# Ordering of the vector engine's running sums over the hidden tiles, which read PSUM directly, in the FFN of the gated-conv/pool macaron step

A Trainium2 kernel in raw Bass, reviewed for correctness before it was run.

## The reference

~~~python
import jax, jax.numpy as jnp
from jax import lax
import numpy as np
D_MODEL = 1024
BATCH = 1
SEQ = 512
DEPTH = 1
DEC_BATCH = 8
DEC_SEQ = 1
PAST_LEN = 4096
PAGE_SIZE = 128
D_CONV = D_MODEL
D_POOL = D_MODEL // 2
N_POOL_GROUPS = 4
POOL_GROUP = D_POOL // N_POOL_GROUPS
POOL_OUT_GROUP = D_MODEL // N_POOL_GROUPS
POOL_WINDOWS = (2, 4, 8, 16)
POOL_STATE = max(POOL_WINDOWS) - 1
CONV_WIDTH = 3
D_FF = ((8 * D_MODEL // 3 + 127) // 128) * 128
ALPHA = (2.0 * DEPTH) ** 0.25
BETA = (8.0 * DEPTH) ** -0.25
LN_EPS = 1e-5
SPLITS = [D_CONV, 2 * D_CONV, 3 * D_CONV, 3 * D_CONV + D_POOL, 3 * D_CONV + D_POOL + D_MODEL]
D_IN = 3 * D_CONV + D_POOL + 2 * D_MODEL
kernel_name = "gated_conv_pool_macaron_deepnorm_step"
def layer_norm(x, g, b):
    xf = x.astype(jnp.float32)
    mu = jnp.mean(xf, axis=-1, keepdims=True)
    var = jnp.mean(jnp.square(xf - mu), axis=-1, keepdims=True)
    y = (xf - mu) * lax.rsqrt(var + LN_EPS)
    return (y * g.astype(jnp.float32) + b.astype(jnp.float32)).astype(x.dtype)
def swiglu(x, wg, wu, wd):
    hid = jax.nn.silu(jnp.einsum('btd,df->btf', x, wg)) * jnp.einsum('btd,df->btf', x, wu)
    return jnp.einsum('btf,fd->btd', hid, wd)
def short_conv(u_ext, conv_w, t_new):
    out = conv_w[0] * u_ext[:, 0:t_new]
    for k in range(1, CONV_WIDTH):
        out = out + conv_w[k] * u_ext[:, k:k + t_new]
    return out
def multiscale_pool(p_ext, pos0, t_new):
    pf = p_ext.astype(jnp.float32)
    bsz = pf.shape[0]
    cs = jnp.concatenate([jnp.zeros((bsz, 1, D_POOL), jnp.float32), jnp.cumsum(pf, axis=1)], axis=1)
    pos = pos0 + jnp.arange(t_new)
    outs = []
    for g, w in enumerate(POOL_WINDOWS):
        sl = slice(g * POOL_GROUP, (g + 1) * POOL_GROUP)
        hi = cs[:, POOL_STATE + 1:POOL_STATE + 1 + t_new, sl]
        lo = cs[:, POOL_STATE + 1 - w:POOL_STATE + 1 - w + t_new, sl]
        cnt = jnp.minimum(pos + 1, w).astype(jnp.float32)[None, :, None]
        outs.append((hi - lo) / cnt)
    mean = jnp.concatenate(outs, axis=-1)
    return (mean - pf[:, POOL_STATE:]).astype(p_ext.dtype)
def hybrid_layer(x, conv_state, pool_state, pos0, ln1_g, ln1_b, ffn1_wg, ffn1_wu, ffn1_wd,
                 w_in, conv_w, pool_w, pool_scale, w_out, ln2_g, ln2_b,
                 ffn2_wg, ffn2_wu, ffn2_wd, ln3_g, ln3_b):
    bsz, t_new, _ = x.shape
    x = layer_norm(ALPHA * x + 0.5 * swiglu(x, ffn1_wg, ffn1_wu, ffn1_wd), ln1_g, ln1_b)
    z = jnp.einsum('btd,de->bte', x, w_in)
    c_g, b_g, h, p, g_a, g_p = jnp.split(z, SPLITS, axis=-1)
    u = c_g * h
    u_ext = jnp.concatenate([conv_state.astype(u.dtype), u], axis=1)
    y_a = b_g * short_conv(u_ext, conv_w, t_new)
    p_ext = jnp.concatenate([pool_state.astype(p.dtype), p], axis=1)
    q = multiscale_pool(p_ext, pos0, t_new)
    y_p = jnp.einsum('btgc,gce->btge', q.reshape(bsz, t_new, N_POOL_GROUPS, POOL_GROUP), pool_w)
    y_p = y_p.reshape(bsz, t_new, D_MODEL) * pool_scale
    m = jax.nn.sigmoid(g_a) * y_a + jax.nn.sigmoid(g_p) * y_p
    x = layer_norm(ALPHA * x + jnp.einsum('btd,de->bte', m, w_out), ln2_g, ln2_b)
    x = layer_norm(ALPHA * x + 0.5 * swiglu(x, ffn2_wg, ffn2_wu, ffn2_wd), ln3_g, ln3_b)
    return x, u_ext[:, -(CONV_WIDTH - 1):], p_ext[:, -POOL_STATE:]
def setup_inputs(seed: int = 0) -> dict:
    key = jax.random.key(seed)
    ks = jax.random.split(key, 24)
    f32 = jnp.float32
    nrm = lambda k, shape, s: jax.random.normal(k, shape, f32) * s
    L = DEPTH
    return {
        "x_prompt": nrm(ks[0], (BATCH, SEQ, D_MODEL), 1.0),
        "x_sample": nrm(ks[1], (DEC_BATCH, DEC_SEQ, D_MODEL), 1.0),
        "state_conv": nrm(ks[2], (L, DEC_BATCH, CONV_WIDTH - 1, D_CONV), 1.0),
        "state_pool": nrm(ks[3], (L, DEC_BATCH, POOL_STATE, D_POOL), 1.0),
        "ln1_g": 1.0 + nrm(ks[4], (L, D_MODEL), 0.02),
        "ln1_b": nrm(ks[5], (L, D_MODEL), 0.02),
        "ffn1_wg": nrm(ks[6], (L, D_MODEL, D_FF), D_MODEL ** -0.5),
        "ffn1_wu": nrm(ks[7], (L, D_MODEL, D_FF), D_MODEL ** -0.5),
        "ffn1_wd": nrm(ks[8], (L, D_FF, D_MODEL), BETA * D_FF ** -0.5),
        "w_in": nrm(ks[9], (L, D_MODEL, D_IN), D_MODEL ** -0.5),
        "conv_w": nrm(ks[10], (L, CONV_WIDTH, D_CONV), CONV_WIDTH ** -0.5),
        "pool_w": nrm(ks[11], (L, N_POOL_GROUPS, POOL_GROUP, POOL_OUT_GROUP), POOL_GROUP ** -0.5),
        "pool_scale": 1.0 + nrm(ks[12], (L, D_MODEL), 0.02),
        "w_out": nrm(ks[13], (L, D_MODEL, D_MODEL), BETA * D_MODEL ** -0.5),
        "ln2_g": 1.0 + nrm(ks[14], (L, D_MODEL), 0.02),
        "ln2_b": nrm(ks[15], (L, D_MODEL), 0.02),
        "ffn2_wg": nrm(ks[16], (L, D_MODEL, D_FF), D_MODEL ** -0.5),
        "ffn2_wu": nrm(ks[17], (L, D_MODEL, D_FF), D_MODEL ** -0.5),
        "ffn2_wd": nrm(ks[18], (L, D_FF, D_MODEL), BETA * D_FF ** -0.5),
        "ln3_g": 1.0 + nrm(ks[19], (L, D_MODEL), 0.02),
        "ln3_b": nrm(ks[20], (L, D_MODEL), 0.02),
    }
def reference(x_prompt, x_sample, state_conv, state_pool, ln1_g, ln1_b, ffn1_wg, ffn1_wu, ffn1_wd,
              w_in, conv_w, pool_w, pool_scale, w_out, ln2_g, ln2_b,
              ffn2_wg, ffn2_wu, ffn2_wd, ln3_g, ln3_b):
    bp = x_prompt.shape[0]
    yp, ys = x_prompt, x_sample
    conv_p, pool_p, conv_s, pool_s = [], [], [], []
    for l in range(DEPTH):
        w = (ln1_g[l], ln1_b[l], ffn1_wg[l], ffn1_wu[l], ffn1_wd[l], w_in[l], conv_w[l], pool_w[l],
             pool_scale[l], w_out[l], ln2_g[l], ln2_b[l], ffn2_wg[l], ffn2_wu[l], ffn2_wd[l],
             ln3_g[l], ln3_b[l])
        zc = jnp.zeros((bp, CONV_WIDTH - 1, D_CONV), yp.dtype)
        zp = jnp.zeros((bp, POOL_STATE, D_POOL), yp.dtype)
        yp, cp, pp = hybrid_layer(yp, zc, zp, 0, *w)
        ys, cs_, ps_ = hybrid_layer(ys, state_conv[l], state_pool[l], PAST_LEN, *w)
        conv_p.append(cp); pool_p.append(pp); conv_s.append(cs_); pool_s.append(ps_)
    return (yp, ys, jnp.stack(conv_p), jnp.stack(pool_p), jnp.stack(conv_s), jnp.stack(pool_s))
_drawn_inputs = setup_inputs
def setup_inputs(seed=0):
    import zlib
    import numpy as np
    out = dict(_drawn_inputs(seed))
    spreads = {}
    factors = {'pool_scale': 8.0, 'ln2_g': 2.842, 'ln2_b': 2.844, 'ln3_g': 2.834, 'ln3_b': 2.948}
    for name, (base, spread) in spreads.items():
        noise = np.random.default_rng([zlib.crc32(name.encode()), seed]).standard_normal(out[name].shape)
        drawn = base * np.exp(spread * noise) if base else spread * noise
        out[name] = __import__('jax').numpy.asarray(drawn.astype(out[name].dtype))
    for name, factor in factors.items():
        out[name] = (out[name] * factor).astype(out[name].dtype)
    return out
~~~

## The kernel before

This version failed with a data race:

~~~text
RaceCondition: Single-core race (core 0)
READ(ps) without proper synchronization with prior op WRITE(ps) which is DVE instruction #71, but this READ is only synchronized with DVE instructions through #68.
Prior Instruction I-3245 : DVE TensorTensor wait:S[q_taken]>=2 out=[dt.float32@ps_set+1024:[[4096, 128], [512, 2], [1, 260]]] in=[dt.float32@temps_set:[[1820, 128], [1, 520]], dt.float32@ps_set+1024:[[4096, 128], [512, 2], [1, 260]]] op=AluOpType.mult  update:S[hid_made1]++1
Current Instruction I-3247 : DVE TensorTensor wait:S[hid_round1]>=3 out=[dt.float32@mid32_set+260:[[3120, 128], [1, 260]]] in=[dt.float32@even32_set+260:[[520, 128], [1, 260]], dt.float32@ps_set+1536:[[4096, 128], [1, 260]]] op=AluOpType.subtract  update:S[mid_step1]++1
~~~

Parts that the change does not touch are left out, as marked.

~~~python
from contextlib import ExitStack
import concourse.bass as bass
from concourse import mybir
ALU = mybir.AluOpType
ACT = mybir.ActivationFunctionType
AX_X = mybir.AxisListType.X
F32 = mybir.dt.float32
F32R = mybir.dt.float32r
P = 128
LN_EPS = 1e-5
POOL_WINDOWS = (2, 4, 8, 16)
BLOCKS = 8
SLOTS = 14
class Signal:
    def __init__(self, sem):
        self.sem, self.n = sem, 0
    def on(self, ins):
        ins.then_inc(self.sem, 1)
        self.n += 1
        return self.n
def build(nc, x_prompt, x_sample, state_conv, state_pool, ln1_g, ln1_b, ffn1_wg, ffn1_wu, ffn1_wd,
          w_in, conv_w, pool_w, pool_scale, w_out, ln2_g, ln2_b, ffn2_wg, ffn2_wu, ffn2_wd,
          ln3_g, ln3_b, y_prompt, y_sample, conv_prompt, pool_prompt, conv_sample, pool_sample):
    depth, D, FF = ffn1_wg.shape
    T = x_prompt.shape[1]
    NS = x_sample.shape[0] * x_sample.shape[1]
    PS = state_pool.shape[2]
    CS = state_conv.shape[2]
    assert depth == 1 and x_prompt.shape[0] == 1 and x_sample.shape[1] == 1
    ALPHA = (2.0 * depth) ** 0.25
    N = T + NS
    H = N // 2
    HB = T - H
    K = D // P
    HK = K // 2
    KF = FF // P
    G = len(POOL_WINDOWS)
    TT = T // P
    assert K == BLOCKS and KF == 22 and K == 2 * G and N % 4 == 0 and H <= 512
    GROUPS = (8, 6, 8)
    GROUP_AT = [sum(GROUPS[:g]) for g in range(len(GROUPS))]
    LAST_GROUP = len(GROUPS) - 1
    assert sum(GROUPS) == KF and LAST_GROUP == 2 and max(GROUPS[:-1]) == 2 * HK and not any(g % 2 for g in GROUPS)
    UNITS = [None]
# ... lines 45 to 49 left out
    NU = len(UNITS) - 1
    LAST_UP = KF - 1
    assert NU % 2 == 0 and UNITS[NU] == ("up", LAST_UP)
    DOWN_PAIR = (3, 0, 1, 3)
    CLOSING = [4, 4, 4]
    EARLY = [K - c for c in CLOSING]
    BETWEEN = [{"offset": (0,), 2: (1,), 3: (2,), K // 2: (3,)}] * 3
    ROW_BANK = (4, 6, 0, 2, 4)
    ROWS_A = H // P
    TURNED_LEFT = TT + 1
    assert D == 1024 and TT - ROWS_A == 2
    KEEP_WARM = 12
    WARM_UP = 16
    HQ = H // 4
    assert H % 4 == 0 and HQ <= P
    with ExitStack() as ctx:
        def sb(name, shape, dt=F32):
            return ctx.enter_context(nc.sbuf_tensor(name, shape, dt))
        def sem(name):
            return ctx.enter_context(nc.semaphore(name))
        def phase(*tensors):
            with ExitStack() as over:
                return [over.enter_context(nc.sbuf_tensor(name, shape, dt)) for name, shape, dt in tensors]
# ... lines 73 to 111 left out
        HID_AT = 8 * HK * H
        MID_LO_AT = HID_AT + 2 * (HK + 1) * H + 4 * HK * H + 3 * HK * H
# ... lines 114 to 116 left out
        LATE_AT = HID_AT + 2 * (HK + 1) * H
# ... lines 118 to 123 left out
        OPENED = 4 * K * P
        HID_LO_AT = HID_AT + 12 * N
        EARLY_HID = 2 * N
# ... lines 127 to 136 left out
        WP = 16 + T
        TAILS = -(-K * (CS + NS) // 8) * 8 + -(-G * (PS + NS) // 8) * 8 + D + G * P
# ... lines 139 to 157 left out
        ps = ctx.enter_context(nc.psum_tensor("ps", [P, 8, 512], F32))
# ... lines 159 to 209 left out
        class Ffn:
            def __init__(self, n):
                self.gate_on = sem(f"gate_on{n}")
                self.on1 = sem(f"on1_{n}")
                self.on2 = sem(f"on2_{n}")
                self.hid_made = sem(f"hid_made{n}")
                self.hid_round = sem(f"hid_round{n}")
                self.hid_ready = sem(f"hid_ready{n}")
# ... lines 218 to 293 left out
        SET = ({"B11": 0, "B21": 1, "B22": 2, "T1": 3, "T3": 4, "T2": 5, "T4": 6},
               {"T4": 7, "B11": 8, "B21": 9, "B22": 10, "T1": 11, "T3": 12, "T2": 13})
        FOR = {"B11": "P1", "B21": "P2", "B22": "Q3", "T1": "Q5", "T3": "P7", "T2": "P6", "T4": "Q4"}
        RING, FIRST, MIXED, SECOND, LAST = ((wh, wl, raw), (first_hi, first_lo, first_raw), (mixed_hi, mixed_lo, mixed_raw),
# ... lines 298 to 340 left out
        DOWN_AT = (8, 10, 12, 2, 0, 4, 6, 8)
        MIX_AT = (2, 10, 12, 0, 4, 6, 8)
        OUT_AT = (12, 6, 8, 10, 0, 4, 2)
# ... lines 344 to 361 left out
        HI, LO, RAW = 0, 1, 2
# ... lines 363 to 374 left out
        MID_NO = {}
# ... lines 376 to 378 left out
        MIDS = [MID_NO[GROUP_AT[g] + GROUPS[g] - 1] for g in range(LAST_GROUP)]
# ... lines 380 to 386 left out
        C_AT, B_AT, H_AT, P_AT = 0, K, 2 * K, 3 * K
        GA_AT, GP_AT = P_AT + G, P_AT + G + K
# ... lines 389 to 544 left out
        def _(act):
# ... lines 546 to 595 left out
            def ffn_steps(n):
# ... lines 597 to 600 left out
                def hid_up(f, pair):
                    act.wait_ge(s.hid_made, f + 1)
                    if f == 0:
                        act.wait_ge(w_used, number[n, "open", 3])
# ... lines 605 to 707 left out
                square_halves(0, range(CLOSING[n]))
                nc.scalar.activation(warm[:], ones_mean[:, 0:1], ACT.Sqrt)
                for h in range(2):
                    act.wait_ge(s.chain, 8 * h + 4)
                    nc.scalar.activation(root[:], variance[:], ACT.Sqrt).then_inc(s.rooted, 1)
                    if h == 0:
                        square_halves(1, BETWEEN[n].get("offset", ()))
                    elif last:
                        row_copies_of(0)
                    act.wait_ge(s.spread, 2 * h + 1)
                    copy(offset[:], bank(1, h)).then_inc(s.offset, 1)
                    if last and h == 1:
                        row_copies_of(1)
                    for kk in range(K // 2):
                        if h == 0 and kk + 1 < K // 2:
                            square_halves(1, BETWEEN[n].get(kk + 1, ()))
                        act.wait_ge(s.scaled, 4 * h + kk + 1)
                        for k in (2 * kk, 2 * kk + 1):
                            b = par[:, (2 * n + 1) * K + k:(2 * n + 1) * K + k + 1]
                            v = half(x32[:, k, :], h)
                            ins = nc.scalar.activation(v, v, ACT.Identity, bias=b)
                        ins.then_inc(s.biased, 1)
                        if not last:
                            act.wait_ge(s.biased, 4 * h + kk + 1)
                            copy(pair_tiles(xh, kk, h), pair_tiles(x32, kk, h)).then_inc(s.round, 1)
                    if h == 0:
                        square_halves(1, BETWEEN[n].get(K // 2, ()))
                if not last:
                    nc.scalar.activation(warm[:], ones_mean[:, 0:1], ACT.Sigmoid if n == 0 else ACT.Silu)
            ffn_steps(0)
            norm_steps(0)
            round_chunk(("mix", 4))
            round_chunk(("mix", 5))
            def reused(used, times):
                if times:
                    act.wait_ge(used, times)
            def mix_group(g):
                def next_chunk(j):
                    c = g * 12 + j + 6
                    round_chunk(("mix", c) if c < 12 * G else ("out", c - 12 * G))
                def copy_c(j, at):
                    act.wait_ge(w_used, number["mix", g * 12 + at])
                    reused(u_made, g * 2 + j)
                    copy(two(csb[:]), pair_of(1 if j == 0 else 0)).then_inc(c_copied, 1)
                def gates(j, at):
                    act.wait_ge(w_used, number["mix", g * 12 + at])
                    reused(a_gated, g * 2 + j)
                    nc.scalar.activation(two(sga[:]), pair_of(2 if j == 0 else 3), ACT.Sigmoid).then_inc(sga_made, 1)
                    next_chunk(at)
                    act.wait_ge(w_used, number["mix", g * 12 + at + 1])
                    reused(p_gated, g * 2 + j)
                    nc.scalar.activation(two(sgp[:]), pair_of(3 if j == 0 else 1), ACT.Sigmoid).then_inc(sgp_made, 1)
                    next_chunk(at + 1)
                    act.wait_ge(m_made, g * 2 + (j + 1))
                    copy(mh[:, g * 2 + j, :], ymix[:]).then_inc(m_round, 1)
                next_chunk(0)
                act.wait_ge(q_made, g + 1)
                copy(qh[:], q32[:]).then_inc(q_round, 1)
                copy_c(0, 1)
                next_chunk(1)
                next_chunk(2)
                next_chunk(3)
                act.wait_ge(w_used, number["mix", g * 12 + 4])
                reused(p_gated, g * 2)
                for j in range(2):
                    copy(two(yp[:, j, :]), pair_of(j)).then_inc(yp_copied, 1)
                next_chunk(4)
                gates(0, 5)
                copy_c(1, 7)
                next_chunk(7)
                next_chunk(8)
                next_chunk(9)
                gates(1, 10)
            for g in range(G):
                mix_group(g)
            round_chunk(("out", 6))
            round_chunk(("out", 7))
            for t in range(EARLY[1]):
                square_tile(1, t)
                round_chunk((1, "open", t))
                if t == 2:
                    act.wait_ge(tails_turned, 1)
                    copied = Signal(tails_copied)
                    for b in range(2):
                        copied.on(copy(utrow[:, b * 512:(b + 1) * 512], ps[0:CS + NS, 6 + b, :]))
                    copied.on(copy(ptrow[:], ps[0:PS + NS, 4, :]))
                    act.wait_ge(tails_copied, 3)
                    act.dma_start(conv_prompt[0, 0], utrow[0:CS, :]).then_inc(tails_out, 16)
                    act.dma_start(conv_sample[0, :, CS - 1, :], utrow[CS:CS + NS, :]).then_inc(tails_out, 16)
                    act.dma_start(pool_prompt[0, 0], ptrow[0:PS, :]).then_inc(tails_out, 16)
                    act.dma_start(pool_sample[0, :, PS - 1, :], ptrow[PS:PS + NS, :]).then_inc(tails_out, 16)
            round_unit(1, 1)
            round_thirteen(1, 1)
            round_twenty_four(1, 1)
            norm_steps(1)
            act.wait_ge(tails_out, 64)
            ffn_steps(1)
            norm_steps(2, last=True)
            act.wait_ge(y_turned, TURNED_LEFT + 1)
            copy(yrow[:, TT - 2, 512:1024], ps[:, ROW_BANK[TT - 2] + 1, :]).then_inc(y_copied[0], 1)
            act.wait_ge(y_turned, TURNED_LEFT + 3)
            copy(ysrow[:, 512:1024], ps[0:NS, ROW_BANK[TT] + 1, :]).then_inc(y_copied[0], 1)
        @block.vector
        def _(dve):
            tt, ts, stt = nc.vector.tensor_tensor, nc.vector.tensor_scalar, nc.vector.scalar_tensor_tensor
            copy = nc.vector.tensor_copy
            dve.wait_ge(const_ready, 3)
            ts(ones_tile[:], ones_mean[:], float(D // P), None, ALU.mult)
            read = Signal(cols_read)
            dve.wait_ge(cols_made, 1)
            read.on(copy(x32[:, :, T:N], ps[:, 7, 0:K * NS].rearrange("p (k n) -> p k n", k=K)))
            def x_hi(k):
                dve.wait_ge(cols_made, 2 + k)
                copy(xh[:, k, 0:T], ps[:, k, :]).then_inc(x_round[0], 1)
            def x_copy(k):
                copy(x32[:, k, 0:T], ps[:, k, :]).then_inc(x_read[0], 1)
            x_hi(0)
            x_copy(0)
            for k in range(2, K, 2):
                x_hi(k)
            for k in range(2, K, 2):
                x_copy(k)
            dve.wait_ge(x_round[1], 1)
            for k in range(K):
                dve.wait_ge(x_read[k % 2], k // 2 + 1)
                tt(xl[:, k, :], x32[:, k, :], xh[:, k, :].bitcast(F32), ALU.subtract).then_inc(x_ready, 1)
            dve.wait_ge(cols_made, K + 2)
            read.on(copy(par[:], ps[:, 7, 0:10 * K]))
            read.on(copy(conv_state[:].rearrange("p k b s -> p (k b s)"), ps[:, 7, 128:128 + K * NS * CS]))
            read.on(copy(pool_state[:].rearrange("p g b s -> p (g b s)"), ps[:, 6, 0:G * NS * PS]))
            def weight_sums(n, p):
                b11, b21, b22, t1, t2, t4 = (slot[n, name, p] for name in ("B11", "B21", "B22", "T1", "T2", "T4"))
                no, cols = unit_no(n, p), kblocks(p) * P
                for name in ("B11", "B22"):
                    dve.wait_ge(land[slot[n, name, p]], landed[n, name, p])
                dve.wait_ge(b12_in[p % 2], 16 * (NU // 2 * n + (p + 1) // 2))
                if free[n, "T1", p]:
                    dve.wait_ge(w_used, max(free[n, "T1", p], free[n, "T3", p]))
                tt(thirteen(raw_slot, n, p), slots(raw_slot, slice(b11, b22 + 1, 2), p),
                   b12[:, p % 2, 0:cols].unsqueeze(1).broadcast_to([P, 2, cols]), ALU.add).then_inc(t13_made, 1)
                dve.wait_ge(t13_made, no)
                if free[n, "T2", p]:
                    dve.wait_ge(w_used, free[n, "T2", p])
                tt(slots(raw_slot, t2, p), slots(raw_slot, t1, p), slots(raw_slot, b22, p), ALU.add).then_inc(t2_made, 1)
                dve.wait_ge(t2_made, no)
                dve.wait_ge(land[b21], landed[n, "B21", p])
                if free[n, "T4", p]:
                    dve.wait_ge(w_used, free[n, "T4", p])
                tt(slots(raw_slot, t4, p), slots(raw_slot, t2, p), slots(raw_slot, b21, p), ALU.add).then_inc(t4_made, 1)
            def rest_thirteen(n, p):
                dve.wait_ge(t13_round, unit_no(n, p))
                tt(thirteen(wl_slot, n, p), thirteen(raw_slot, n, p), thirteen(wh_slot, n, p).bitcast(F32),
                   ALU.subtract).then_inc(t13_ready, 1)
            def rest_twenty_four(n, p):
                dve.wait_ge(t24_round, unit_no(n, p))
                tt(twenty_four(wl_slot, n, p), twenty_four(raw_slot, n, p), twenty_four(wh_slot, n, p).bitcast(F32),
                   ALU.subtract).then_inc(t24_ready, 1)
            def form_sums(n):
                done = 4 * n
                tt(form(form32, 0), quarter(x32, 1, 0), quarter(x32, 1, 1), ALU.subtract).then_inc(form_made, 1)
                dve.wait_ge(form_made, done + 1)
                tt(form(form32, 1), form(form32, 0), quarter(x32, 0, 0), ALU.subtract).then_inc(form_made, 1)
                dve.wait_ge(form_made, done + 2)
                tt(form(form32, 2), form(form32, 1), quarter(x32, 0, 1), ALU.add).then_inc(form_made, 1)
                tt(form(form32, 3), quarter(x32, 0, 0), quarter(x32, 1, 0), ALU.subtract).then_inc(form_made, 1)
                dve.wait_ge(form_made, done + 4)
            def form_rest(n, i):
                dve.wait_ge(form_round, 4 * n + i + 1)
                tt(form_lo[:, i, :], form32[:, i, :], form_hi[:, i, :].bitcast(F32), ALU.subtract).then_inc(form_ready, 1)
            SCALED_IN = {2: (0, 1), 4: (2, 3), 6: (4,), 8: (5,), 9: (6,), 10: (7,)}
            def up_steps(n):
                s = ffn[n]
                def hid_opened(f):
                    dve.wait_ge(s.gate_on, f + 1)
                    dve.wait_ge(w_used, number[n, "open", 2 * f + 1])
                    tt(pair_of(2 * f + 1), two(gate[f]), pair_of(2 * f + 1), ALU.mult).then_inc(s.hid_made, 1)
                def hid_rest(f, pair):
                    dve.wait_ge(s.hid_round, f + 1)
                    i = (f - GROUP_AT[group_of(f)]) // 2
                    def rest(lo, whole, hi):
                        return tt(lo, whole, hi.bitcast(F32), ALU.subtract)
                    if f % 2 == 0 and (group_of(f) < LAST_GROUP or f == GROUP_AT[-1]):
                        ins = rest(one_lo[:, one_at(f), :], bank(pair, 0), one_hi[:, one_at(f), :])
                        if f == GROUP_AT[-1]:
                            ins = rest(rest_lo, bank(pair, 1), rest_hi)
                    elif group_of(f) < LAST_GROUP:
                        ins = rest(two_lo[:, :, i, :], pair_of(pair), two_hi[:, :, i, :])
                    else:
                        i = f - GROUP_AT[-1] - 1
                        ins = rest(two(late_lo[:, i, :]), pair_of(pair), two(late_hi[:, i, :]))
                    ins.then_inc(s.hid_ready, 1)
                step = Signal(s.mid_step)
                def fourth_sum(i):
                    return tt(half(xl32[:, i, :], 1), even32[:, 0, :], even32[:, 1, :], ALU.subtract)
                def mid_sums(f, pair):
                    i = (f - GROUP_AT[group_of(f)]) // 2
                    dve.wait_ge(s.hid_round, f + 1 - f % 2)
                    if f % 2 == 0:
                        fourth_sum(i).then_inc(s.mid_made, 1)
                        return
                    first = step.on(tt(mid32[:, 0, i, :], even32[:, 1, :], bank(pair, 1), ALU.subtract))
                    if i == 0:
                        fourth_sum(i)
                    dve.wait_ge(s.mid_step, first)
                    second = step.on(tt(mid32[:, 1, i, :], mid32[:, 0, i, :], even32[:, 0, :], ALU.subtract))
                    dve.wait_ge(s.mid_step, second)
                    tt(mid32[:, 2, i, :], mid32[:, 1, i, :], bank(pair, 0), ALU.add).then_inc(s.mid_made, 1)
                def mid_rest(f):
                    i = (f - GROUP_AT[group_of(f)]) // 2
                    dve.wait_ge(s.mid_round, MID_NO[f])
                    if f % 2:
                        ins = tt(mid_lo[:, :, i, :], mid32[:, :, i, :], mid_hi[:, :, i, :].bitcast(F32), ALU.subtract)
                    if f % 2 == 0 or i == 0:
                        ins = tt(half(xl[:, i, :], 1), half(xl32[:, i, :], 1), half(xh[:, i, :], 1).bitcast(F32),
                                 ALU.subtract)
                    ins.then_inc(s.mid_ready, 1)
                def gate_first(p):
                    dve.wait_ge(w_used, number[n, "P2", p])
                    dve.wait_ge(kept, 3 * unit_no(n, p) - 2)
                    tt(gate_sum, first_p, bank((p + 1) % 2, 0), ALU.add).then_inc(p_taken, 1)
                def up_first(p):
                    dve.wait_ge(w_used, number[n, "Q3", p])
                    dve.wait_ge(kept, 3 * unit_no(n, p))
                    tt(half(up_sum, 0), bank(2, (p + 1) % 2), first_u, ALU.subtract).then_inc(u_taken, 1)
                def up_second(p):
                    dve.wait_ge(w_used, number[n, "P7", p])
                    dve.wait_ge(kept, 3 * unit_no(n, p) - 1)
                    tt(half(up_sum, 1), first_q, bank((p + 1) % 2, 1), ALU.subtract).then_inc(q_taken, 1)
                def hid_pair(p):
                    f = UNITS[p][1]
                    dve.wait_ge(s.on1, f - 1)
                    dve.wait_ge(s.on2, f - 1)
                    dve.wait_ge(u_taken, unit_no(n, p))
                    dve.wait_ge(q_taken, unit_no(n, p))
                    both = pair_of((p + 1) % 2)
                    tt(both, two(up_sum), both, ALU.mult).then_inc(s.hid_made, 1)
                def down_first(p):
                    j, q, no, done = UNITS[p][2], (p + 1) % 2, unit_no(n, p), parts_no(p - 1)
                    tiles = x32[:, 2 * j:2 * j + 2, 0:H]
                    dve.wait_ge(norm[2 * n].turn, 2 * j + 2)
                    if done:
                        dve.wait_ge(s.part, done)
                    dve.wait_ge(kept, 3 * no)
                    a, b = x32[:, 2 * j, 0:H], x32[:, 2 * j + 1, :]
                    tt(a, a, first_p, ALU.add).then_inc(p_taken, 1)
                    tt(b, b, first_uq, ALU.add).then_inc(u_taken, 1)
                    dve.wait_ge(w_used, number[n, "Q3", p])
                    dve.wait_ge(p_taken, no)
                    dve.wait_ge(u_taken, no)
                    stt(tiles, ps[:, 2 * q:4 + q + 1:4 - q, 0:H], 0.5, tiles, ALU.mult, ALU.add).then_inc(s.part, 1)
                def down_second(p):
                    j = UNITS[p][2]
                    dve.wait_ge(w_used, number[n, "P7", p])
                    y = half(x32[:, 2 * j + 1, :], 1)
                    stt(y, bank((p + 1) % 2, 1), -0.5, y, ALU.mult, ALU.add).then_inc(q_taken, 1)
                def down_fourth(p):
                    j = UNITS[p][2]
                    dve.wait_ge(w_used, number[n, "Q4", p])
                    y = half(x32[:, 2 * j, :], 1)
                    stt(y, bank((p + 1) % 2, 1), 0.5, y, ALU.mult, ALU.add).then_inc(s.part, 1)
                def unit_steps(p):
                    was, now = UNITS[p - 1] or ("open", 1), UNITS[p]
                    if was[0] == "up":
                        up_second(p - 1)
                    elif was[0] == "down":
                        down_second(p - 1)
                    if p < NU:
                        weight_sums(n, p + 1)
                        rest_thirteen(n, p + 1)
                    if was[0] == "up":
                        hid_pair(p - 1)
                    elif was[0] == "down":
                        down_fourth(p - 1)
                    f, pair = (was[1], p % 2 if was[0] == "up" else 3) if was[0] != "down" else (None, None)
                    if f in MID_NO and f % 2:
                        mid_sums(f, pair)
                    if was[0] == "up":
                        hid_rest(f, pair)
                    if f in MID_NO and f % 2 == 0:
                        mid_sums(f, pair)
                    if p < NU:
                        rest_twenty_four(n, p + 1)
                    scale_residual(2 * n, SCALED_IN.get(p, ()))
                    if now[0] == "up":
                        gate_first(p)
                        up_first(p)
                    else:
                        down_first(p)
                    if f in MID_NO:
                        mid_rest(f)
                if n == 1:
                    rest_thirteen(n, 1)
                    rest_twenty_four(n, 1)
                    dve.wait_ge(norm[1].biased, 8)
                form_sums(n)
                if n == 0:
                    weight_sums(n, 1)
                form_rest(n, 0)
                if n == 0:
                    rest_thirteen(n, 1)
                form_rest(n, 1)
                if n == 0:
                    rest_twenty_four(n, 1)
                form_rest(n, 2)
                form_rest(n, 3)
                hid_opened(0)
                hid_opened(1)
                hid_rest(0, 1)
                hid_rest(1, 3)
                for p in range(1, NU + 1):
                    unit_steps(p)
                up_second(NU)
                hid_pair(NU)
                hid_rest(LAST_UP, (NU + 1) % 2)
                dve.wait_ge(s.part, parts_no(NU))
            def scale_residual(n, tiles):
                if tiles:
                    dve.wait_ge(x_ready, K) if n == 0 else dve.wait_ge(norm[n - 1].ready, K)
                for k in tiles:
                    ts(x32[:, k, :], x32[:, k, :], ALPHA, None, ALU.mult).then_inc(norm[n].turn, 1)
            def norm_steps(n, taken, pairs, weight, last=False):
                s = norm[n]
                dve.wait_ge(s.turn, K)
                dve.wait_ge(w_used, taken(0))
                y = two(x32[:, 0, :])
                stt(y, pair_of(pairs[0]), weight, y, ALU.mult, ALU.add).then_inc(s.turn, 1)
                dve.wait_ge(s.turn, K + 1)
                copy(two(xh[:, 0, :]), y).then_inc(s.turn, 1)
                dve.wait_ge(s.shift, 2)
                tt(y, y, pair_of(2), ALU.subtract).then_inc(s.centred, 1)
                for t in range(1, K):
                    y = two(x32[:, t, :])
                    tt(y, y, pair_of(2), ALU.subtract).then_inc(s.shifted, 1)
                def add(m, c, h=None):
                    n_added = m - 1
                    part = (lambda a: a) if h is None else (lambda a: half(a, h))
                    dve.wait_ge(s.centred, m + 1)
                    if n_added:
                        dve.wait_ge(s.c_sum, n_added)
                    tt(part(tile_sum), part(tile_sum) if n_added else x32[:, 0, :], c, ALU.add).then_inc(s.c_sum, 1)
                    dve.wait_ge(s.squared, m + 1)
                    if n_added:
                        dve.wait_ge(s.q_sum, n_added)
                    tt(part(square_sum), part(square_sum), part(square), ALU.add).then_inc(s.q_sum, 1)
                first = EARLY[n]
                for t in range(1, first):
                    dve.wait_ge(w_used, taken(t))
                    dve.wait_ge(s.shifted, t)
                    y = two(x32[:, t, :])
                    stt(y, pair_of(pairs[t]), weight, y, ALU.mult, ALU.add).then_inc(s.centred, 1)
                    add(t, x32[:, t, :])
                if n == 1:
                    weight_sums(1, 1)
                def tile_halves(h, tiles):
                    for i in tiles:
                        t = first + i
                        if h == 0:
                            dve.wait_ge(s.half_done, i + 1)
                        else:
                            dve.wait_ge(w_used, taken(t))
                        dve.wait_ge(s.shifted, t)
                        y = half(x32[:, t, :], h)
                        stt(y, bank(i, h), weight, y, ALU.mult, ALU.add).then_inc(s.centred, 1)
                        add(first + CLOSING[n] * h + i, y, h)
                def normalise(h):
                    link = Signal(s.chain)
                    link.n = 8 * h
                    def then(ins):
                        dve.wait_ge(s.chain, link.on(ins))
                    var, t, r = variance[:], newton[:], root[:]
                    dve.wait_ge(s.stats, h + 1)
                    then(copy(means[:], ps[0:HQ, h, 0:8]))
                    then(tt(var, means[:, 0:4], means[:, 0:4], ALU.mult))
                    then(tt(var, means[:, 4:8], var, ALU.subtract))
                    then(ts(var, var, 0.0, LN_EPS, ALU.max, ALU.add))
                    dve.wait_ge(s.rooted, h + 1)
                    then(nc.vector.reciprocal(r, r))
                    then(tt(t, r, r, ALU.mult))
                    then(stt(t, t, -0.5, var, ALU.mult, ALU.mult))
                    then(stt(r, t, 1.5, r, ALU.add, ALU.mult))
                    assert link.n == 8 * (h + 1)
                    def minus(kk):
                        tt(pair_tiles(x32, kk, h), pair_tiles(x32, kk, h), offset_twice, ALU.subtract).then_inc(s.minus, 1)
                    between = BETWEEN[n] if h == 0 else {}
                    tile_halves(1, between.get("offset", ()))
                    dve.wait_ge(s.offset, h + 1)
                    minus(0)
                    dve.wait_ge(s.spread, 2 * h + 2)
                    copy(rstd[:], bank(0, h)).then_inc(s.rstd, 1)
                    dve.wait_ge(s.rstd, h + 1)
                    shared = last and h == 1
                    for kk in range(K // 2):
                        tile_halves(1, between.get(kk, ()))
                        if shared and kk:
                            dve.wait_ge(pool_minus, kk)
                        else:
                            dve.wait_ge(s.minus, 4 * h + kk + 1)
                        for k in (2 * kk, 2 * kk + 1):
                            v = half(x32[:, k, :], h)
                            ins = stt(v, v, par[:, 2 * n * K + k:2 * n * K + k + 1], rstd[:], ALU.mult, ALU.mult)
                        ins.then_inc(s.scaled, 1)
# ... lines 1109 to 1571 left out
_INS = ["x_prompt", "x_sample", "state_conv", "state_pool", "ln1_g", "ln1_b", "ffn1_wg", "ffn1_wu", "ffn1_wd",
        "w_in", "conv_w", "pool_w", "pool_scale", "w_out", "ln2_g", "ln2_b", "ffn2_wg", "ffn2_wu", "ffn2_wd",
        "ln3_g", "ln3_b"]
def kernel(**inputs):
# ... lines 1576 to 1581 left out
    for name in _INS:
        a = _np.ascontiguousarray(inputs[name])
        arrays[f"in_{name}_dram"] = a
        args.append(nc.dram_tensor(f"in_{name}_dram", a.shape, _mybir.dt.from_np(a.dtype), kind="ExternalInput").ap())
# ... lines 1586 to 1590 left out
    for i, shape in enumerate(outs):
        args.append(nc.dram_tensor(f"out_{i}_dram", shape, F32, kind="ExternalOutput").ap())
# ... lines 1593 to 1596 left out
~~~

## The change

The FFN down projection uses a seven-product scheme, which needs sums and differences of an even and an odd hidden tile. The even tile is kept in `even32`, while the odd tile is read straight from the PSUM pair where `hid_pair` has just multiplied it in place. The change makes `mid_sums` wait on `hid_made` for the odd tile before its first PSUM read. The sums can then begin as soon as the product is finished, without waiting for the scalar engine to round that tile.

~~~diff
--- before.py
+++ after.py
@@ -904,8 +904,9 @@
                     dve.wait_ge(s.hid_round, f + 1 - f % 2)
                     if f % 2 == 0:
                         fourth_sum(i).then_inc(s.mid_made, 1)
                         return
+                    dve.wait_ge(s.hid_made, f + 1)
                     first = step.on(tt(mid32[:, 0, i, :], even32[:, 1, :], bank(pair, 1), ALU.subtract))
                     if i == 0:
                         fourth_sum(i)
                     dve.wait_ge(s.mid_step, first)
~~~

## The check

The check is the build for the chip, then a run in the instruction-level simulator with its race detector on. The run must end, and the outputs must be finite and agree with the reference within bounds. The ways it can end:

A. it passes
B. a data race: two accesses to the same memory (SBUF, PSUM or DRAM) that nothing orders, a PSUM bank conflict among them
C. a semaphore race: a wait that different increments can meet, or an increment or clear that is not ordered with a wait and can change what the wait sees
D. deadlock or hang: instructions wait on each other for ever, whether the build finds the cycle, the simulator stops, or the run times out
E. NaN or inf turns up in an output or on the way
F. wrong values: finite, but they differ from the reference by more than the check allows
G. a read of memory that was never written or still holds another tile's data, or an access out of bounds
H. the build refuses the kernel: no space, an operand or instruction that the hardware rules do not allow, or a check of the builder such as low-precision accumulation
I. the chip stops the program with an error

## The review, before the run

**The reported race.** DVE #71 is `tt(both, two(up_sum), both, ALU.mult).then_inc(s.hid_made, 1)` for unit 2, so f = 3. It writes banks 2 and 3. The next instruction reads bank 3 into `mid32[:, 0, 1, :]`. It had waited only on `hid_round >= f + 1 - f % 2`, which is 3 and covers tile 2. A same-engine read after write needs a semaphore wait, so this was a true hazard.

**The count.** `hid_made` rises twice in `hid_opened` and once per `hid_pair`. The units begin at f = 2, so the product of tile f brings it to exactly f + 1. The new wait asks for f + 1, which is 4 at f = 3. Only DVE increments this semaphore, and each `Ffn` has its own. No other increment can meet the wait.

**Deadlock.** In `unit_steps`, `hid_pair(p - 1)` is issued before `mid_sums(f, pair)` on the same engine. The awaited increment is always earlier in the queue. For f = 1 the value 2 was already implied by `hid_rest(1, 3)`, so no cross-engine edge is added.

**Rest of the chain.** The second sum waits on `mid_step` for the first, and the third waits for the second. The third reads `bank(pair, 0)`, which the same in-place product wrote, so the new wait covers it. `fourth_sum(i)` reads only `even32`, ordered by `hid_round`. The increment of `mid_made` comes last, so rounding on ACT follows all of them. It rises once per f in `MID_NO`.

**Reuse of `even32`.** ACT may rewrite it for tile f + 1 only after `hid_made >= f + 2`. That increment comes from a DVE instruction behind all sums of tile f. Safe.

**Reuse of the PSUM pair.** For up units, odd `mid_sums` precedes `hid_rest`, whose `hid_ready` reports the pair consumed. Only f = 1 runs after its `hid_rest`. That case, on pair 3, had executed before the old failure, together with the PE work of units 1 and 2.

**Reuse of `mid32` and `xl32`.** `mid_rest` waits for `mid_round`, so rounding of the old values is finished before a later group writes. `fourth_sum` for i = 0 is deferred to the odd tile. At the group boundary this fits the down units having drained: `down_second` and `down_fourth` wait on `w_used` for P7 and Q4. The exact `UNITS` order is not shown, so this rests partly on inference.

**Numerics and layout.** The four sums match `form_sums` term by term: even[1] − odd[1], then − even[0], then + odd[0], and separately even[0] − even[1]. The change alters no shape, dtype or address. No new memory is read.

**Least trusted place.** From f = 3 on, `mid_sums` and ACT's `hid_up` both start at `hid_made >= f + 1`. DVE reads one bank of the pair while ACT may be reading the same pair to round it; `hid_round >= f + 1` would have separated them. These are two reads, so they are not a data race in the sense of the reported message. The Trainium skill's PSUM page does say that two engines reading one bank and quadrant at once collide on silicon. A detector that counts read against read would stop here. The reported message is a read-after-write check, and nothing shown suggests that read pairs are tested.

A second reserve is that everything after DVE #72 was unreached in the failed run, and much of it is not shown. The visible down and norm chains carry their own waits (`s.part`, `p_taken`, `u_taken`, `s.turn`, `s.chain`).

Chances: A 0.66, B 0.19, C 0.02, D 0.03, E 0.01, F 0.05, G 0.02, H 0.01, I 0.01.

Forecast: A

## The result

The version failed with a data race.

~~~text
PsumBankConflict: PSUM bank conflict (core 0): Activation READ(ps) and the earlier DVE READ(ps) both use PSUM bank 3, partitions 0-31, and nothing orders them: the earlier instruction is DVE instruction #72 and engine Activation is only synchronized with DVE instructions through #71. Two engines may not access one 2048-byte PSUM bank within the same 32-partition quadrant at the same time, reads included and whether or not their bytes overlap (here partitions 0-127 on DVE and 0-127 on Activation): the bank is one single-ported RAM per partition and the hardware does not arbitrate. On trn2 the NEFF runs to completion and NRT reports TRAINIUM_NC_ERROR_TYPE_PSUM_COLLISION (NRT_EXEC_COMPLETED_WITH_ERR, code 1004), a colliding read can return corrupted data and a colliding Activation or DVE write is mostly dropped; measured for every pairing of a PE write, an Activation read or write and a DVE read or write in one block, clean across quadrants and across banks. Order the two with a semaphore wait, or put them on different banks. (neuron-cc's scheduler fences such pairs, in a pass concourse does not run; Tile serializes the accesses to each PSUM bank.)
Prior Instruction I-3249 : DVE TensorTensor wait:S[hid_made1]>=4 out=[dt.float32@mid32_set+260:[[3120, 128], [1, 260]]] in=[dt.float32@even32_set+260:[[520, 128], [1, 260]], dt.float32@ps_set+1536:[[4096, 128], [1, 260]]] op=AluOpType.subtract  update:S[mid_step1]++1
Current Instruction I-1361 : ACT Activation wait:S[hid_made1]>=4 out=[dt.float32r@two_hi_set+260:[[2080, 128], [1040, 2], [1, 260]]] in=[dt.float32@ps_set+1024:[[4096, 128], [512, 2], [1, 260]], 0, 1, 0] func=ActivationFunctionType.Copy  update:S[hid_round1]++1
~~~

## The repair

A later version passed the same check. Against the failing version:

~~~diff
--- before.py
+++ after.py
@@ -895,23 +895,22 @@
                     else:
                         i = f - GROUP_AT[-1] - 1
                         ins = rest(two(late_lo[:, i, :]), pair_of(pair), two(late_hi[:, i, :]))
                     ins.then_inc(s.hid_ready, 1)
                 step = Signal(s.mid_step)
                 def fourth_sum(i):
                     return tt(half(xl32[:, i, :], 1), even32[:, 0, :], even32[:, 1, :], ALU.subtract)
                 def mid_sums(f, pair):
                     i = (f - GROUP_AT[group_of(f)]) // 2
-                    dve.wait_ge(s.hid_round, f + 1 - f % 2)
+                    dve.wait_ge(s.hid_round, f + 1)
                     if f % 2 == 0:
                         fourth_sum(i).then_inc(s.mid_made, 1)
                         return
-                    dve.wait_ge(s.hid_made, f + 1)
                     first = step.on(tt(mid32[:, 0, i, :], even32[:, 1, :], bank(pair, 1), ALU.subtract))
                     if i == 0:
                         fourth_sum(i)
                     dve.wait_ge(s.mid_step, first)
                     second = step.on(tt(mid32[:, 1, i, :], mid32[:, 0, i, :], even32[:, 0, :], ALU.subtract))
                     dve.wait_ge(s.mid_step, second)
                     tt(mid32[:, 2, i, :], mid32[:, 1, i, :], bank(pair, 0), ALU.add).then_inc(s.mid_made, 1)
                 def mid_rest(f):
                     i = (f - GROUP_AT[group_of(f)]) // 2
@@ -966,41 +965,47 @@
                     dve.wait_ge(w_used, number[n, "Q4", p])
                     y = half(x32[:, 2 * j, :], 1)
                     stt(y, bank((p + 1) % 2, 1), 0.5, y, ALU.mult, ALU.add).then_inc(s.part, 1)
                 def unit_steps(p):
                     was, now = UNITS[p - 1] or ("open", 1), UNITS[p]
                     if was[0] == "up":
                         up_second(p - 1)
                     elif was[0] == "down":
                         down_second(p - 1)
+                    f, pair = (was[1], p % 2 if was[0] == "up" else 3) if was[0] != "down" else (None, None)
+                    even = f is not None and f % 2 == 0
                     if p < NU:
                         weight_sums(n, p + 1)
-                        rest_thirteen(n, p + 1)
+                        if not even:
+                            rest_thirteen(n, p + 1)
                     if was[0] == "up":
                         hid_pair(p - 1)
                     elif was[0] == "down":
                         down_fourth(p - 1)
-                    f, pair = (was[1], p % 2 if was[0] == "up" else 3) if was[0] != "down" else (None, None)
+                    if p < NU and even:
+                        rest_thirteen(n, p + 1)
                     if f in MID_NO and f % 2:
+                        if f - 1 in MID_NO:
+                            mid_rest(f - 1)
                         mid_sums(f, pair)
                     if was[0] == "up":
                         hid_rest(f, pair)
                     if f in MID_NO and f % 2 == 0:
                         mid_sums(f, pair)
                     if p < NU:
                         rest_twenty_four(n, p + 1)
                     scale_residual(2 * n, SCALED_IN.get(p, ()))
                     if now[0] == "up":
                         gate_first(p)
                         up_first(p)
                     else:
                         down_first(p)
-                    if f in MID_NO:
+                    if f in MID_NO and f % 2:
                         mid_rest(f)
                 if n == 1:
                     rest_thirteen(n, 1)
                     rest_twenty_four(n, 1)
                     dve.wait_ge(norm[1].biased, 8)
                 form_sums(n)
                 if n == 0:
                     weight_sums(n, 1)
                 form_rest(n, 0)
~~~

## Which parts matter

Each of these was run through the same check:

- only the part of the repair at lines 904 to 904 (from `dve.wait_ge(s.hid_round, f + 1 - f % 2)`) of the failing version: passed the check
- only the part of the repair at lines 908 to 908 (from `dve.wait_ge(s.hid_made, f + 1)`) of the failing version: failed with a data race ("RaceCondition: Single-core race (core 0) / READ(ps) without proper synchronization with prior op WRITE(ps) which is DVE instruction #71, but this READ is only synchronized with DVE instructions through #68. / Prior Instruction I-3245 : DVE TensorTensor wait:S[q_taken]>=2 out=[dt.float32@ps_set+1024:[[4096, 128], [512, 2], [1, 260]]] in=[dt.float32@temps_set:[[1820, 128], [1, 520]], dt.float32@ps_set+1024:[[4096, 128], [512, 2], [1, 260]]] op=AluOpType.mult  update:S[hid_made1]++1")
- only the part of the repair at lines 975 to 977 (from `if p < NU:`) of the failing version: deadlocked ("DeadlockException: Deadlock detected! / simulate(): machine quiescent with 7 timeline(s) still parked — deadlock: /   core 0 I-101: parked on SemWait { wait: SyncWait { sync_type: semaphore, id: 142, ant_name: Some("w_used"), wait_mode: sem_ge_imm, wait_value: Some(23), wait_reg: None }, receive_overhead_ns: 0 }")
- only the part of the repair at lines 997 to 997 (from `if f in MID_NO:`) of the failing version: failed with a data race, as before

## Why

**The two instructions.** The earlier one is the first running sum, `tt(mid32[:, 0, i, :], even32[:, 1, :], bank(pair, 1), ALU.subtract)`. It is DVE #72 and reads `ps_set+1536`, which is bank 3. The later one is ACT's rounding copy into `two_hi`. It reads `ps_set+1024` with `[512, 2]`, which is banks 2 and 3. Both cover all 128 partitions.

**The tile.** Both carry `wait:S[hid_made1]>=4`. In `mid_sums` and in `hid_up` the wait is `f + 1`, so f = 3. Then i = 3 // 2 = 1, and 1 × 260 is the `+260` in both output addresses.

**The order of events.** DVE #71 is `tt(both, two(up_sum), both, ALU.mult).then_inc(s.hid_made, 1)`. It writes banks 2 and 3 and raises `hid_made` to 4. That one increment releases two readers:
- ACT, through `act.wait_ge(s.hid_made, f + 1)`, reads both banks to round the tile.
- DVE, through the added `dve.wait_ge(s.hid_made, f + 1)`, reads bank 3 for the first sum.

ACT is therefore ordered after #71, and nothing orders it against #72. The message says this: Activation "is only synchronized with DVE instructions through #71". The other wait in `mid_sums`, `hid_round >= f + 1 - f % 2`, comes to 3 and covers only the rounding of the even tile.

The change cured the reported read after write. It left DVE and ACT side by side on one bank. By the code, the version before had the same gap, and its run stopped earlier at the read after write.

Tile f = 1 does not show the fault. Its `hid_rest(1, 3)` waits for `hid_round >= 2` earlier on DVE than its `mid_sums`.

**What cures it.** Line 904 becomes `dve.wait_ge(s.hid_round, f + 1)`. ACT raises `hid_round` from the rounding copy itself, so DVE starts its PSUM reads after ACT has finished with the pair. This is real ordering and not a silenced check. The third sum's read of `bank(pair, 0)` is covered by the same wait. Line 904 alone, with the `hid_made` wait still in place, passed.

**What is not the cure.** Deleting line 908 alone brings back the first race. Once 904 is in, that wait is redundant, because ACT rounds tile f only after `hid_made >= f + 1`. The full repair passed without it. Lines 904 and 908 together without the other edits were not run.

The remaining edits reorder `unit_steps` and are not needed for the cure, since line 904 alone passed. They move `rest_thirteen` behind `hid_pair` for even tiles, and `mid_rest` of an even tile to just before the next odd tile's sums. Line 997 alone still failed with a data race.

Lines 975–977 alone deadlocked. In code order, `weight_sums(n, p + 1)` is issued. Then `rest_thirteen` is skipped for an even tile, and the line that issues it later belongs to another part. Its `t13_ready` increment is then never made. The tool shows an instruction parked on `w_used` at 23. That it sits downstream of the missing increment is an inference, because the waiters on `t13_ready` are left out.

**Not settled.** Why the reordering was made is not shown. Its effect on speed is not shown either.

## On a chip

Yes, by the Trainium skill's PSUM page: ScalarE and VectorE reads that overlap on one bank and 32-partition quadrant raised a collision in every execute measured on trn2, the run ended with status 1004, and colliding readers mostly got wrong data. Here one increment releases both reads, so they can overlap, but this kernel was not run on a chip.

## The review in hindsight

The review named the cause and chose A. Under "Least trusted place" it wrote that "DVE reads one bank of the pair while ACT may be reading the same pair to round it", and that "`hid_round >= f + 1` would have separated them". That wait is the repair.

The step that went wrong is "The reported message is a read-after-write check, and nothing shown suggests that read pairs are tested." It inferred the detector's whole reach from one message. The check's own definition of a data race counts a PSUM bank conflict, and the PSUM page the review cited names read against read as a collision. With the unordered pair on one bank already found, those two facts decide for B.

The code gave a further sign. `hid_rest` reads the same pair and waits on `hid_round` at f + 1, while the changed line waits on the same event that starts ACT.

The reasoning on the count, the deadlock and tile f = 1 agrees with the runs.

## What to carry to other kernels

When a missing wait on PSUM is repaired, list every engine that the same increment releases, not only the writer and the reader in the message. Two engines that only read one bank and quadrant still need an order between them, so wait on the other reader's completion or use another bank. The first message of a run names one hazard, and curing it may uncover a second at the same instruction.
